# A change to a kernel

A Trainium2 kernel in raw Bass. Each change is traced through the code before it is run; then its result is given, and at the end why.

## The inputs

From the reference program:

~~~python
D_MODEL = 1024
BATCH = 1
SEQ = 256
DEPTH = 1
EPS = 1e-6
GRID_W = 64
D_MIX = D_MODEL
GLA_HEADS = 4
GLA_DK = 64
GLA_DV = 128
GLA_KEY_WIDTH = GLA_HEADS * GLA_DK
GLA_WIDTH = GLA_HEADS * GLA_DV
GLA_GATE_RANK = 16
GLA_GATE_NORM = 16.0
GLA_CHUNK = 64
ATT_HEADS = 8
ATT_KV_HEADS = 2
ATT_HEAD_DIM = 64
ATT_WIDTH = ATT_HEADS * ATT_HEAD_DIM
ATT_KV_WIDTH = ATT_KV_HEADS * ATT_HEAD_DIM
Q_BLOCK = 128
ROPE_THETA = 10000.0
N_GROUPS = 8
EXPERTS_PER_GROUP = 8
N_EXPERTS = N_GROUPS * EXPERTS_PER_GROUP
TOP_K = 2
D_EXPERT = 512
MOE_BLOCK = 128
IN_SIZES = (GLA_KEY_WIDTH, GLA_KEY_WIDTH, GLA_WIDTH, GLA_WIDTH,
            GLA_GATE_RANK, GLA_GATE_RANK,
            ATT_WIDTH, ATT_KV_WIDTH, ATT_KV_WIDTH)
D_IN = 2336
N_MEM = 256
NORM_EPS = 1e-6
NEG_INF = -1e30
MIX_WIDTH = D_MODEL
MOBA_WIDTH = MIX_WIDTH // 2
RET_WIDTH = MIX_WIDTH - MOBA_WIDTH
MOBA_HEAD_DIM = 64
MOBA_HEADS = MOBA_WIDTH // MOBA_HEAD_DIM
MOBA_BLOCK = 256
MOBA_TOPK = 3
MOBA_Q_BLOCK = 32
def setup_inputs(seed=0):
    out = dict(first_inputs(seed))
    for name, value in second_inputs(seed + 1).items():
        if name != "x":
            out[name + "_2"] = value
    return out
def setup_inputs(seed=0):
    import zlib
    import numpy as np
    out = dict(_drawn_inputs(seed))
    spreads = {}
    factors = {'gla_up_fwd_bias': 2.936,
     'gla_out_gain': 3.78,
     'q_norm_gain': 2.859,
     'k_norm_gain': 2.768,
     'b_group': 4.863,
     'b_expert': 5.897,
     'att_out_gain': 4.025,
     'norm2_gain': 2.816}
    for name, (base, spread) in spreads.items():
        noise = np.random.default_rng([zlib.crc32(name.encode()), seed]).standard_normal(out[name].shape)
        drawn = base * np.exp(spread * noise) if base else spread * noise
        out[name] = __import__('jax').numpy.asarray(drawn.astype(out[name].dtype))
    for name, factor in factors.items():
        out[name] = (out[name] * factor).astype(out[name].dtype)
    return out
~~~

## The kernel

This version passes the check below. Parts that the changes do not touch are left out, as marked.

~~~python
from contextlib import ExitStack
import numpy as np
import concourse.bass as bass
from concourse import mybir
F32 = mybir.dt.float32
I32 = mybir.dt.int32
ALU = mybir.AluOpType
ACT = mybir.ActivationFunctionType
AX = mybir.AxisListType
P = 128
SEQ, D = 256, 1024
TT = SEQ // P
KD = D // P
EPS = 1e-6
GLA_H, GLA_DK, GLA_DV, GLA_CHUNK, GLA_RANK = 4, 64, 128, 64, 16
GATE_NORM = 16.0
GQA_H, GQA_KV, HD = 8, 2, 64
NG, EPG, NE, F_EXP = 8, 8, 64, 512
D_IN = 2336
# ... lines 20 to 26 stand in the diff
POST_RING = len(POST_SLOTS)
MOBA_H, RET_H, RET_DK, RET_DV = 8, 4, 64, 128
CROSS_H, CROSS_D = 4, 256
D_FF = 2816
# ... lines 31 to 37 left out
RING, SLOT = 6, 4096
# ... lines 39 to 49 left out
MOE_UNITS = [(part, q) for q in range(BATCH) for part in ("gate", "up", "down")]
assert len(MOE_UNITS) == 2 * RING
def shape_constants():
# ... lines 53 to 83 left out
    at, n = {}, 0
    for name, a in cols.items():
        at[name] = (n, n + a.shape[1])
        n += a.shape[1]
    c1 = np.concatenate([np.asarray(a, f) for a in cols.values()], 1)
# ... lines 89 to 110 left out
def build(nc, t_in, consts, out):
    c1_at, c2_at = consts["c1_at"], consts["c2_at"]
    with ExitStack() as ctx:
        def sb(name, cols, dt=F32):
            return ctx.enter_context(nc.sbuf_tensor(name, [P, cols], dt))
        sems, counted = {}, {}
        for signal, stages in (
# ... lines 118 to 120 left out
                ("tp", "n1 mm mix n2 pm mix2 pc pf"),
                ("Ta", "n1 mm mix n2 pm mix2 pc cmix pf"),
                ("Tv", "n1 mm mix n2 pm mix2 pc cmix pf")):
            base = 0
            for group in stages.split():
                names = group.split("+")
# ... lines 127 to 134 stand in the diff
                    counted[f"{stage}_{signal}"] = ("all_" + signal, base, 1)
                    base += n
        for signal in ("sc", "nm", "exp", "scaled", "ptp", "PT", "pv"):
            for stage, base in (("gqa", 0), ("moba", 8), ("cross", 14)):
                counted[f"{stage}_{signal}"] = ("attention_" + signal, base, 1)
        for signal, name in (("gs_mm", "sc"), ("gs_tp", "ptp"), ("gs_act", "exp"), ("gs_dve", "PT")):
            counted[signal] = ("attention_" + name, 22, 1)
        for signal, base in (("gu_mm", 0), ("down_mm", 4), ("down_fin", 8)):
            counted[signal] = ("ffn_mm", base, 1)
        for signal, name, base in (("w1_second", "late_in0", 0), ("w1_third", "late_in1", 0),
# ... lines 145 to 157 stand in the diff
            if stage in ("p1", "silu11", "p7", "p5", "silu384"):
                return at("gs_act", 5 * i + 1 + ("p1", "silu11", "p7", "p5", "silu384").index(stage))
            if stage == "sums":
                return at("gs_dve", max(4 * i - 2, 1))
            return at("gs_dve", {"mult11": 4 * i + 3, "join": 4 * i + 4, "mult384": 4 * i + 5}[stage] - (i == last))
        for signal in ("moe_g", "moe_gu", "moe_d"):
            counted[signal] = (signal, 1, 1)
        def S(name):
            name = counted.get(name, (name,))[0]
            if name not in sems:
                sems[name] = ctx.enter_context(nc.semaphore(name))
            return sems[name]
        def at(name, value):
            _, base, stride = counted.get(name, (name, 0, 1))
            return S(name), base + stride * value
        ring = sb("ring", RING * SLOT)
        x = sb("x", TT * D).rearrange("p (t d) -> p t d", t=TT)
        xn = sb("xn", TT * D).rearrange("p (t d) -> p t d", t=TT)
        xT_ = sb("xT", KD * SEQ)
        xT = xT_.rearrange("p (k s) -> p k s", k=KD)
        mix_ = sb("mix", TT * D)
        mix = mix_.rearrange("p (t d) -> p t d", t=TT)
        big = sb("big", 6144)
        aux = sb("aux", 8192)
        c1 = sb("c1", consts["c1"].shape[1])
        c2 = sb("c2", KD * SEQ)
        gla_mask = aux[:, 7680:8192].bitcast(I32)
        row_gain = sb("row_gain", 2 * D).rearrange("p (r d) -> p r d", r=2)
# ... lines 186 to 188 left out
        stat = sb("stat", 128)
        rounds_i = sb("rounds_i", 1, I32)
        def C1(name, lo=0, hi=None):
            a, b = c1_at[name]
            return c1[:, a + lo:(b if hi is None else a + hi)]
        def C2(name, lo=0, hi=None):
# ... lines 195 to 197 left out
        bank = [ctx.enter_context(nc.psum_tensor(f"bank{i}", [P, 512], F32)) for i in range(8)]
# ... lines 199 to 264 left out
        proj2 = big[:, :].rearrange("p (t c) -> p t c", t=TT)
# ... lines 266 to 271 left out
        dead = c1_at["cum_f"][0]
# ... lines 273 to 278 left out
        in2_scale = stat[:, 112:114]
        mem_junk = aux[:, 1024:3072].rearrange("p (t d) -> p t d", t=TT)
        att_sq = [mix[:, 0, 0:512], mem_junk[:, 1, 0:512]]
        att_fold = [v[:, 0:P] for v in att_sq]
        att_inv = stat[:, 118:120]
# ... lines 284 to 302 stand in the diff
        ret_g = xn_flat[:, 1024:2048].rearrange("p (t c) -> p t c", t=TT)
        y = mix
        c_qT = big[:, 0:2048].rearrange("p (k s) -> p k s", k=KD)
        ffT = big[:, 0:KF * SEQ].rearrange("p (k s) -> p k s", k=KF)
        down_T = 2 * [aux[:, 3072:6144], aux[:, 0:3072]] + [aux[:, 3072:6144], aux[:, 6144:7680]]
# ... lines 308 to 362 left out
        def down_parts(n):
# ... lines 364 to 366 left out
            rows = [down_S[n][:, P * h * i:P * h * (i + 1)].rearrange("p (k s) -> p k s", k=h) for i in range(4)]
# ... lines 368 to 371 left out
        def product_bank(name, u, t):
            return 2 + u - 2 * t if name == "co" else (2 * u + t) % 4
        def post_slot(u):
            return slot(POST_SLOTS[u % POST_RING])
        def post_wait(eng, u):
            eng.wait_ge(*at(f"w2_in{u % POST_RING}", 32 * (u // POST_RING + 1)))
        block = ctx.enter_context(nc.Block())
        @block.sync
        def _(sp):
# ... lines 381 to 395 left out
            def moe_load(u, expert):
                part, _ = MOE_UNITS[u]
# ... lines 398 to 404 left out
            def moe_slot_free(u, done):
                part, q = MOE_UNITS[u - RING]
# ... lines 407 to 410 left out
            rows = chunks(t_in["w_ckv_2"][0])
# ... lines 412 to 461 left out
            for u, (src, view, signal, value) in enumerate(post):
                if u < POST_RING:
                    part, q = MOE_UNITS[RING + (POST_SLOTS[u] - G2) % RING]
# ... lines 465 to 475 left out
            for n, (t, lo, hi) in enumerate(((0, 0, D), (1, 0, 512), (1, 512, D))):
                sp.wait_ge(*at("ffn_x", n + 1))
                sp.dma_start(out_rows[:, t, lo:hi], x[:, t, lo:hi]).then_inc(S("stored"), 16)
            sp.wait_ge(*at("stored", 16 * 3))
        @block.gpsimd
        def _(pool):
# ... lines 482 to 497 left out
            def rstd(name, n, width, col, ready):
                pool.wait_ge(*at(f"{name}_ss", ready))
                pool.tensor_scalar(stat[:, col:col + n], stat[:, col:col + n], 1.0 / width, EPS, ALU.mult,
                                   ALU.add).then_inc(S("pool_chain"), 1)
                pool_chain[0] += 1
                pool.wait_ge(*at("pool_chain", pool_chain[0]))
                pool.tensor_tensor(stat[:, col:col + n], stat[:, col:col + n], C1("neghalf", 0, n),
                                   ALU.pow).then_inc(S(f"{name}_rstd"), 1)
# ... lines 506 to 515 left out
                rstd_tile("mm", t, 36)
# ... lines 517 to 543 left out
            load(row_gain[:, 0, :], t_in["g_post_mix_2"][0:1, :].to_broadcast([P, D]), "postmix_in")
            for t in range(TT):
                rstd_tile("pm", t, 38)
# ... lines 547 to 556 stand in the diff
            pool.wait_ge(*at("om_x", TT))
            load(row_gain[:, 0, :], t_in["g_post_ffn_2"][0:1, :].to_broadcast([P, D]), "postffn_in")
            for t in range(TT):
# ... lines 560 to 563 left out
            pool.tensor_tensor(stat[:, 117:118], stat[:, 114:115], stat[:, 115:116], ALU.add).then_inc(S("pool_chain"), 1)
            pool.wait_ge(*at("pool_chain", pool_chain[0] + 1))
            pool.tensor_scalar(stat[:, 117:118], stat[:, 117:118], 1.0, EPS, ALU.mult, ALU.add).then_inc(S("pool_chain"), 1)
            pool.wait_ge(*at("pool_chain", pool_chain[0] + 2))
            pool.wait_ge(*at("last_ss", 3))
            pool.tensor_tensor(stat[:, 116:117], stat[:, 116:117], stat[:, 117:118], ALU.add).then_inc(S("pool_chain"), 1)
            pool.wait_ge(*at("pool_chain", pool_chain[0] + 3))
            pool.tensor_tensor(stat[:, 57:58], stat[:, 116:117], C1("neghalf", 0, 1), ALU.pow).then_inc(S("of_rstd"), 1)
        @block.tensor
        def _(pe):
            def transposes(name, src, t, b0=None):
                if b0 is None:
                    pe.wait_ge(*at(f"{name}_n", t + 1))
                    b0 = 4 + 2 * t
                for k in range(KD):
                    i = pe.transpose(bank[b0 + k // 4][:, (k % 4) * P:(k % 4 + 1) * P],
                                     src[:, t, k * P:(k + 1) * P], ident)
                i.then_inc(S(f"{name}_tp"), 1)
# ... lines 582 to 587 left out
            def product(name, lhsT, u, t, w, n=512, third=None, rows=None):
                for k in range(KD):
                    if k == 3 and third:
                        third()
                    a = rows(k, t) if rows else lhsT[:, k, t * P:(t + 1) * P]
                    i = pe.matmul(bank[product_bank(name, u, t)][:, 0:n], a, w[:, k, :],
                                  start=(k == 0), stop=(k == KD - 1))
                i.then_inc(S(f"{name}_mm"), 1)
# ... lines 596 to 602 left out
            def linear_T(name, g, rhsT, j0=0, tiles=slice(0, SEQ), middle=None, free=None):
                w = post_slot(g).rearrange("p (k c) -> p k c", k=KD)
                lo, hi = tiles.start, tiles.stop
# ... lines 606 to 847 left out
            def gla_out(t):
# ... lines 849 to 851 left out
                for r in range(2):
# ... lines 853 to 857 left out
                    parts = [(di, ch) for di in range(2) for ch in (2 * t, 2 * t + 1)
# ... lines 859 to 1013 left out
            def unit_of(g):
                return post_slot(g).rearrange("p (k c) -> p k c", k=KD)
            def post_linear(name, T, lhsT, u, g):
                post_wait(pe, g)
                linear(name, T, lhsT, u, unit_of(g))
            def out_linear(name, T, g, next_T):
                for t in range(TT):
                    wait_T(T, t)
                    for u in range(2):
                        if t == 0:
                            post_wait(pe, g + u)
                        product(name, xT, u, t, unit_of(g + u),
                                third=(lambda: transposes(next_T, xn, 0)) if (t, u) == (1, 1) else None)
# ... lines 1027 to 1029 left out
            def in2_seven(u):
                (b11, b12, b21, b22), (t1, t2, t4) = in2_parts(u)
                s1, s2, s3, s4 = in2_S
                x00, x01, _, x11 = [gs_x[t][j] for t in range(TT) for j in range(2)]
                def block_product(b, left, right, first=True):
                    for k in range(4):
                        i = pe.matmul(in2_bank[u][b][:, 0:SEQ], left[:, k, :], right[:, k, :], start=(first and k == 0),
                                      stop=(k == 3), skip_group_check=not first)
                        if k == 3:
# ... lines 1039 to 1074 stand in the diff
                            if k == KD - 1:
                                i.then_inc(S("in2_mm"), 1)
                            yield
            in2_steps = in2_products()
# ... lines 1079 to 1084 stand in the diff
                if part == 1:
                    pe.wait_ge(*at("ck_ev", 2))
                for half in range(2):
                    for j in range(2):
# ... lines 1089 to 1091 left out
                i.then_inc(S("k_tp"), 1)
                project2(steps)
            pe.wait_ge(*at("rope", 1))
# ... lines 1095 to 1102 left out
            def moba_scores(n):
                if n >= 2:
                    pe.wait_ge(*at("moba_nm", n))
# ... lines 1106 to 1115 left out
            def moba_turn(n):
                pe.wait_ge(*at("moba_scaled", n + 1))
                if n >= 1:
                    pe.wait_ge(*at("moba_PT", n))
# ... lines 1120 to 1122 left out
            def moba_values(pair):
                pe.wait_ge(*at("moba_PT", 2 * pair + 2))
# ... lines 1125 to 1127 left out
                if pair == 1:
                    pe.wait_ge(*at("moba_o", 1))
# ... lines 1130 to 1139 left out
            def mix2_transposes(t):
                pe.wait_ge(*at("mix2_n", t + 1))
                for k in range(4):
                    i = pe.transpose(bank[4 + 2 * t + k // 2][:, (k % 2) * P:(k % 2 + 1) * P], mix[:, t, 512 + k * P:512 + (k + 1) * P], ident)
                i.then_inc(S("mix2_tp"), 1)
            def mix2_rows(k, t):
                if k < 4:
                    return moba_oT[t][:, k * P:(k + 1) * P]
                if k == 4:
                    wait_T("mix2", t)
                return xT[:, k, t * P:(t + 1) * P]
            def ret_scores(r):
                if r == 0:
                    pe.wait_ge(*at("r_T", 2))
                else:
                    pe.wait_ge(*at("ret_decayed", 2))
                for lo, hi, c in ((0, SEQ, 0), (P, SEQ, SEQ)):
                    for odd in range(2):
                        o = 64 * odd
                        i = pe.matmul(bank[6 + odd][:, c:c + hi - lo], r_kT[o:o + 64, r, c // 2:c // 2 + P], r_qT[o:o + 64, r, lo:hi],
                                      start=True, stop=True)
                        if c:
                            i.then_inc(S("ret_sc"), 1)
            pe.wait_ge(*at("m_T", 4))
            for n in range(8):
                if n < 6 and n % 2 == 0:
                    moba_scores(n)
                if n >= 3 and n % 2 == 1:
                    moba_values((n - 3) // 2)
                project2(3)
# ... lines 1170 to 1189 stand in the diff
                        c = t * P if k == 0 else SEQ
# ... lines 1191 to 1209 stand in the diff
                wait_T("pc", t)
                for u in range(2):
                    if t == 0:
                        post_wait(pe, 8 + u)
                    linear_T("cq", 8 + u, xT, 2 * u, slice(t * P, (t + 1) * P),
# ... lines 1215 to 1228 left out
            for j in range(4):
                if j % 2 == 0:
                    post_wait(pe, 12 + j // 2)
# ... lines 1232 to 1247 left out
            def gate_up_products(i):
# ... lines 1249 to 1255 left out
                post_wait(pe, 12 + GU_FIRST + i)
# ... lines 1257 to 1286 left out
            for n in range(4):
                post_wait(pe, G_DOWN + n)
                pe.wait_ge(*at("ff_h", 4 * n + 4))
                pe.wait_ge(*at("down_T", n + 1))
# ... lines 1291 to 1299 left out
            for n in (4, 5):
                post_wait(pe, G_DOWN + n)
                pe.wait_ge(*at("down_T", n + 1))
# ... lines 1303 to 1305 left out
            for part in range(2):
                down_product(4, "P4", part, part + 1)
                down_product(5, "P4", part, part + 1).then_inc(S("down_fin"), 1)
        @block.scalar
        def _(act):
            A = nc.scalar.activation
            act_chain = [0]
            def link(i):
                i.then_inc(S("act_chain"), 1)
                act_chain[0] += 1
                act.wait_ge(*at("act_chain", act_chain[0]))
# ... lines 1317 to 1323 left out
            def evac_T(name, gain=None, dst=xT, tiles=range(TT), b0=(4, 6)):
                for t in tiles:
# ... lines 1326 to 1329 left out
                    else:
                        for k in range(4):
                            i = A(dst[:, k, t * P:(t + 1) * P], src[:, k * P:(k + 1) * P], ACT.Copy,
                                  scale=col_gain[:, gain, k:k + 1])
                    i.then_inc(S(f"{name}_Ta"), 1)
# ... lines 1335 to 1340 stand in the diff
                              ).then_inc(S("colgain_in"), 16)
            act.dma_start(gain_rows[7 * KD:7 * KD + 4, :], t_in["att_out_gain"][0].rearrange("(k p) -> k p", p=P)
                          ).then_inc(S("colgain_in"), 16)
# ... lines 1344 to 1350 left out
            squares("n1", x, 0, mix, lambda t: act.wait_ge(*at(f"x_in{t}", 16)))
            act.dma_start(c1[:, P + 32:], consts["c1"][:, P + 32:]).then_inc(S("c1_rest"), 16)
            act.wait_ge(*at("n1_rstd", 1))
            def in_evac(u):
                c, n = IN_UNITS[u]
                act.wait_ge(*at("in_mm", 2 * u + 1))
                A(proj[:, 0, c:c + n], bank[0][:, 0:n], ACT.Copy, scale=stat[:, 0:1]).then_inc(S("in_ev0"), 1)
            in_evac(0)
            squares("mm", mem, 36, mem_junk, lambda t: act.wait_ge(*at(f"mem_in{t}", 16)))
# ... lines 1360 to 1425 left out
            def silu_gate(t):
                act.wait_ge(*at(f"in_ev{t}", 5))
                A(gla_sg[:, t, :], proj[:, t, C_GG:C_GG + 512], ACT.Silu).then_inc(S("gg_silu"), 1)
# ... lines 1429 to 1437 left out
            for t in range(TT):
# ... lines 1439 to 1442 left out
                A(xn[:, t, :].rearrange("p (k q) -> p q k", k=KD), x[:, t, :].rearrange("p (q k) -> p q k", k=KD), ACT.Copy,
                  scale=stat[:, 4 + t:5 + t]).then_inc(S("n2_n"), 1)
# ... lines 1445 to 1457 left out
            with act.Fori(0, rounds) as c, act.Fori(0, NB) as b:
                it = c * NB + b
                act.wait_ge(*at("moe_selT_tp", it + 1))
                A(sel_gateT, bank[5][:, 0:SEQ], ACT.Copy).then_inc(S("moe_selT"), 1)
                for q in range(BATCH):
# ... lines 1463 to 1471 left out
                    A(eg[:, q % 2, :], bank[q % 2][:, 0:P], ACT.Silu).then_inc(S("moe_e"), 1)
# ... lines 1473 to 1476 left out
                    for m in (0, 2):
                        A(y_batch[TOK * q:TOK * (q + 1), SEQ * m:SEQ * (m + 1)],
                          bank[6 + q % 2][TOK * m:TOK * (m + 1), 0:SEQ], ACT.Copy).then_inc(S("moe_y_a"), 1)
# ... lines 1480 to 1487 left out
            def evac_even(name, n, dst_of, bank_of, scale=1.0):
                for u in range(n):
                    act.wait_ge(*at(f"{name}_mm", 2 * u + 1))
                    A(dst_of(u), bank_of(u), ACT.Copy, scale=scale).then_inc(S(f"{name}_ev0"), 1)
# ... lines 1492 to 1503 stand in the diff
                act.wait_ge(*at("in2_mm", IN2_MM[u] + 1))
                if u == 0:
                    act.wait_ge(*at("in2_scale", 1))
                A(proj2[:, 0, IN2_UNITS[u]:IN2_UNITS[u] + 512], bank[0][:, :], ACT.Copy, scale=in2_scale[:, 0:1]).then_inc(S("in2_ev0"), 1)
            def moba_exp(n):
                act.wait_ge(*at("moba_nm", n + 1))
                t, heads = MOBA_GROUPS[n]
                w = (t + 1) * P
                for j, h in enumerate(heads):
                    c = MOBA_H * t + h
                    p = m_probs[:, n % 2, j * w:(j + 1) * w]
                    i = A(p, p, ACT.Exp, bias=negmax[:, c:c + 1], accum_out=esum[:, c:c + 1])
                i.then_inc(S("moba_exp"), 1)
            in2_evac(0)
            for n in range(4):
                act.wait_ge(*at("k_tp", 1 + n // 2))
# ... lines 1520 to 1549 stand in the diff
            def y_half(name, t):
                for u in range(2):
                    act.wait_ge(*at(f"{name}_mm", 2 * u + t + 1 if name == "down" else 2 * t + u + 1))
                    A(y[:, t, 512 * u:512 * (u + 1)], bank_y(name, u, t)[:, :], ACT.Copy).then_inc(S(f"{name}_ev{t}"), 1)
# ... lines 1554 to 1581 left out
            for j in range(4):
                act.wait_ge(*at("gu_mm", j + 1))
                A(ff_e[:, j % 4, :], bank[j % 4][:, 0:SEQ], ACT.Silu).then_inc(S("ff_silu"), 1)
            def gate_up_rest(i):
                quads = gate_up_buffers(i)[1]
                act.wait_ge(*gs_at("join", i))
                A(quads[:, :, 0, :], quads[:, :, 0, :], ACT.Silu).then_inc(S("gs_act"), 1)
            def gate_up_turned(i):
                j = 2 * (GU_FIRST + i)
                act.wait_ge(*at("gs_tp", i + 1))
                A(ffT[:, j:j + 2, :].rearrange("p k s -> p (k s)"), bank[7][:, :], ACT.Copy).then_inc(S("ff_h"), 2)
            act.wait_ge(*at("ff_h", 4))
            for i in range(GU_SEVEN):
# ... lines 1595 to 1598 left out
                A(p1, gate_up_bank(i, 0), ACT.Copy).then_inc(S("gs_act"), 1)
# ... lines 1600 to 1602 left out
                A(e11, gate_up_bank(i, 0)[:, 0:P], ACT.Silu).then_inc(S("gs_act"), 1)
                act.wait_ge(*at("gs_mm", 7 * i + 4))
                A(p7, gate_up_bank(i, 2), ACT.Copy).then_inc(S("gs_act"), 1)
# ... lines 1606 to 1608 left out
                A(p5, gate_up_bank(i, 3), ACT.Copy).then_inc(S("gs_act"), 1)
# ... lines 1610 to 1612 left out
            A(down_p1, DOWN_BANK["P1"][:, :], ACT.Copy).then_inc(S("down_p1"), 1)
            y_square("down", "of", 56, 0)
            for n, c in enumerate(LAST_PARTS):
                act.wait_ge(*at("down_ev1", n + 1))
                A(xn[:, 1, c], y[:, 1, c], ACT.Square, scale=D ** -0.5, accum_out=stat[:, 114 + n:115 + n]).then_inc(S("last_ss"), 1)
        @block.vector
        def _(dve):
# ... lines 1620 to 1622 left out
            def link(i):
                i.then_inc(S("dve_chain"), 1)
                dve_chain[0] += 1
                dve.wait_ge(*at("dve_chain", dve_chain[0]))
# ... lines 1627 to 1702 left out
            def gla_keys(i4):
                di, r = i4 // 2, i4 % 2
                dve.wait_ge(*at("sum_exp", 2 * di + 2))
                last = slice(63, 128, 64) if di == 0 else slice(0, 128, 64)
# ... lines 1707 to 1966 left out
            V.memset(stat[:, 121:122], 0.0).then_inc(S("moe_x"), 1)
# ... lines 1968 to 1974 left out
                        i = V.tensor_scalar(dst_of(u), bank_of(u), scale, None, ALU.mult)
                    i.then_inc(S(f"{name}_ev1"), 1)
            def two_chunks(dst, j):
# ... lines 1978 to 1990 stand in the diff
                def joined(dst, b, s, a):
                    return V.scalar_tensor_tensor(dst, in2_bank[u][b][:, 0:SEQ], s, a, ALU.mult, ALU.add)
                if part == "P6":
                    dve.wait_ge(*at("in2_mm", IN2_MM[u] + 2))
                    dve.wait_ge(*at("in2_ev0", IN2_EV[0][u] + 1))
                    joined(c12, 1, r[0], c12)
                    joined(c21, 1, r[1], c21).then_inc(S("in2_ev1"), 1)
                elif part == "P5":
                    dve.wait_ge(*at("in2_mm", IN2_MM[u] + 4))
                    dve.wait_ge(*at("in2_ev1", IN2_EV[1][u] + 1))
                    joined(c22, 2, r[1], c21).then_inc(S("in2_ev1"), 1)
                elif part == "P7":
                    dve.wait_ge(*at("in2_mm", IN2_MM[u] + 5))
                    dve.wait_ge(*at("in2_ev1", IN2_EV[1][u] + 2))
                    joined(c22, 3, r[1], c22).then_inc(S("in2_ev1"), 1)
                elif part == "P3":
                    dve.wait_ge(*at("in2_mm", IN2_MM[u] + 6))
                    joined(c12, 2, r[0], c12).then_inc(S("in2_ev1"), 1)
                else:
                    dve.wait_ge(*at("in2_mm", IN2_MM[u] + 7))
                    joined(c21, 3, r[1], c21).then_inc(S("in2_ev1"), 1)
            for t in range(TT):
                dve.wait_ge(*at("pm_Ta", t + 1))
                dve.wait_ge(*at("pm_Tv", t + 1))
            s1, s2, s3, s4 = in2_S
            V.tensor_tensor(s3, gs_x[0][0], gs_x[1][0], ALU.subtract)
# ... lines 2017 to 2023 stand in the diff
                    dve.wait_ge(*at("in2_scale", 2))
# ... lines 2025 to 2031 stand in the diff
                            .to_broadcast([P, TT, nh, hw]) for f in ("cos", "sin"))
                tmp = [rope_tmp[:, n, :, 0:nh * hw].rearrange("p t (h d) -> p t h d", d=hw) for n in range(4)]
# ... lines 2034 to 2039 stand in the diff
                t, heads = MOBA_GROUPS[n]
                w, c = (t + 1) * P, MOBA_H * t + heads[0]
                dve.wait_ge(*at("moba_sc", n + 1))
# ... lines 2043 to 2047 left out
                V.tensor_reduce(negmax[:, c:c + 2 * len(heads) - 1:2], p, AX.X, ALU.max, negate=True
                                ).then_inc(S("moba_nm"), 1)
            def moba_scale(n):
# ... lines 2051 to 2053 left out
                dve.wait_ge(*at("moba_exp", n + 1))
# ... lines 2055 to 2059 left out
            def moba_PT(n):
                dve.wait_ge(*at("moba_ptp", n + 1))
                if n >= 2:
                    dve.wait_ge(*at("moba_pv", n // 2 * 2))
                V.tensor_copy(m_probsT[n % 2], bank[4][:, :]).then_inc(S("moba_PT"), 1)
            def moba_output(t):
                dve.wait_ge(*at("moba_pv", 2 if t == 0 else 6))
                V.tensor_copy(moba_oT[t], bank[5][:, :]).then_inc(S("moba_o"), 1)
# ... lines 2068 to 2072 left out
            def ret_decay(h):
                dve.wait_ge(*at("ret_sc", h + 1))
                V.tensor_tensor(r_scores[:, h, :], bank[6 + h % 2][:, 0:W], C2("decay", h * W, (h + 1) * W), ALU.mult
# ... lines 2076 to 2092 stand in the diff
            moba_max(1)
# ... lines 2094 to 2127 stand in the diff
                                r_square[:, t, :].rearrange("p (h d) -> p h d", h=RET_H), AX.X, ALU.add).then_inc(S("ret_ss"), 1)
# ... lines 2129 to 2135 stand in the diff
                ro = ret_o[:, t, :].rearrange("p (h d) -> p h d", h=RET_H)
                link(V.tensor_tensor(ro, ro, stat[:, 40 + RET_H * t:40 + RET_H * (t + 1)].unsqueeze(2)
                                     .to_broadcast([P, RET_H, RET_DV]), ALU.mult))
                dve.wait_ge(*at("rg_silu", t + 1))
                V.tensor_tensor(mix[:, t, 512:1024], ret_o[:, t, :], ret_g[:, t, :], ALU.mult).then_inc(S("mix2_n"), 1)
# ... lines 2141 to 2149 left out
            def add_normed(of, col, signal, t, parts=1):
                dve.wait_ge(*at(f"{of}_rstd", t + 1))
                for n in range(parts):
                    c = slice(n * D // parts, (n + 1) * D // parts)
                    V.scalar_tensor_tensor(x[:, t, c], y_gained[:, c], stat[:, col + t:col + t + 1], x[:, t, c],
                                           ALU.mult, ALU.add).then_inc(S(signal), 1)
# ... lines 2156 to 2201 left out
            def down_sums(n):
# ... lines 2203 to 2208 left out
                b11, b12, b21, b22 = w[:, 0, :, 0, :], w[:, 0, :, 1, :], w[:, 1, :, 0, :], w[:, 1, :, 1, :]
# ... lines 2210 to 2212 left out
                V.tensor_tensor(t4, b21, t2, ALU.subtract).then_inc(S("down_T"), 1)
# ... lines 2214 to 2311 left out
def kernel(**inputs):
# ... lines 2313 to 2321 left out
    c1, c1_at, c2, c2_at, mask = shape_constants()
# ... lines 2323 to 2328 left out
~~~

## The check

Each version is built for the chip and then run in the instruction-level simulator with its race detector on. The run must end, and the outputs must be finite and agree with the reference within bounds. A version can fail by a data race, a semaphore race, a deadlock, NaN or inf, wrong values, a read of memory that it has not written, or a refusal by the build. The simulator fills memory that was never written with NaN and refuses most reads of bytes that still belong to an earlier tile.

## Change 1, to the kernel above

~~~diff
--- before.py
+++ after.py
@@ -20,7 +20,8 @@
 C_GQ, C_GK, C_GV, C_GG, C_Z, C_AQ, C_AK, C_AV = 0, 256, 512, 1024, 1536, 1568, 2080, 2208
 D_IN2 = 3072
 C_MQ, C_MK, C_MV, C_RQ, C_RK, C_RV, C_RG = 0, 512, 1024, 1536, 1792, 2048, 2560
-IN2_UNITS = [C_MQ, C_MK, C_MV, C_RQ, C_RV, C_RG]
+IN2_UNITS = [C_MQ, C_MK, C_MV, C_RQ, C_RG, C_RV]
+IN2_SEVEN = (1, 2, 3, 4, 5)
 MOBA_GROUPS = [(0, (0, 2, 4, 6)), (0, (1, 3, 5, 7)), (1, (0, 2)), (1, (1, 3)), (1, (4, 6)), (1, (5, 7))]
 POST_SLOTS = (2, 3, 4, 5, 0)
 POST_SCRATCH = 1
@@ -127,8 +128,11 @@
                 for i, stage in enumerate(names):
                     counted[f"{stage}_{signal}"] = ("all_" + signal, base + i + 1 - len(names), len(names))
                 base += (1 if group == "gqa" else TT) * len(names)
-        for signal, counts in (("mm", (10, 4, 22, 4, 4, 4)), ("ev0", (5, 2, 8, 2, 2, 2)),
-                               ("ev1", (5, 2, 14, 2, 2, 2))):
+        def in2_count(seven, plain):
+            return [sum(seven if v in IN2_SEVEN else plain for v in range(u)) for u in range(7)]
+        IN2_MM, IN2_EV = in2_count(7, 2), (in2_count(2, 1), in2_count(5, 1))
+        for signal, counts in (("mm", (10, 4, IN2_MM[6], 4, 4, 4)), ("ev0", (5, 2, IN2_EV[0][6], 2, 2, 2)),
+                               ("ev1", (5, 2, IN2_EV[1][6], 2, 2, 2))):
             base = 0
             for stage, n in zip("in out in2 out2 cq co".split(), counts):
                 if (stage, signal) != ("out", "ev0"):
@@ -145,13 +149,17 @@
                                    ("w2_in3", "late_in0", 16), ("w2_in4", "late_in1", 16)):
             counted[signal] = (name, base, 1)
         FIRST_QUARTERS = ("w1_first", "w1_second", "w1_third", "w1_in0")
-        counted["in2_T"], counted["down_T"] = ("down_T", 0, 1), ("down_T", 2, 1)
-        IN2_MM = (0, 2, 9, 16, 18, 20, 22)
-        IN2_EV = ((0, 1, 3, 5, 6, 7, 8), (0, 1, 6, 11, 12, 13, 14))
+        counted["in2_T"], counted["down_T"] = ("down_T", 0, 1), ("down_T", 4 * len(IN2_SEVEN), 1)
+        def in2_sum(u, part):
+            return at("in2_T", 4 * IN2_SEVEN.index(u) + 1 + ("t1", "t2", "b12", "t4").index(part))
+        def in2_joined(u, part):
+            return at("in2_ev1", IN2_EV[1][u] + 1 + ("P6", "P5", "P7", "P3", "P4").index(part))
         def in2_ready(eng, t, n):
             eng.wait_ge(*at(f"in2_ev{t}", IN2_EV[t][n]))
-            if t == 0 and n >= 2:
-                eng.wait_ge(*at("in2_ev1", IN2_EV[1][min(n, 3)]))
+            if t == 0:
+                seven = [u for u in IN2_SEVEN if u < n]
+                if seven:
+                    eng.wait_ge(*in2_joined(seven[-1], "P3"))
         counted["k_tp"], counted["att_sq"] = ("att_sum", TT, 1), ("gqa_sq", TT, 1)
         def gs_at(stage, i):
             last = GU_SEVEN - 1
@@ -284,19 +292,21 @@
         memT = c2[:, :].rearrange("p (k s) -> p k s", k=KD)
         post_scratch = slot(POST_SCRATCH)
         in2_S = [aux[:, 2048 + 512 * m:2560 + 512 * m].rearrange("p (k s) -> p k s", k=4) for m in range(4)]
-        in2_T = {1: [post_scratch[:, 1024 * m:1024 * (m + 1)] for m in range(3)],
-                 2: [mix_[:, 0:1024], mix_[:, 1024:2048], c1[:, dead:dead + D]]}
-        in2_bank = {1: bank[0:4], 2: [bank[0], bank[1], bank[6], bank[7]]}
+        in2_T = {1: [post_scratch[:, 1024 * m:1024 * (m + 1)] for m in range(3)]}
+        in2_T[2] = in2_T[4] = [mix_[:, 0:1024], mix_[:, 1024:2048], c1[:, dead:dead + D]]
+        in2_T[3] = in2_T[5] = [row_gain[:, 1, :], aux[:, 6144:7168], aux[:, 7168:8192]]
+        in2_bank = {1: bank[0:4], 5: [bank[0], bank[2], bank[1], bank[3]]}
+        in2_bank[2] = in2_bank[3] = in2_bank[4] = [bank[0], bank[1], bank[6], bank[7]]
         m_qT = post_scratch[:, 0:1024].rearrange("p (r s) -> p r s", r=4)
         m_kT = post_scratch[:, 1024:2048].rearrange("p (r s) -> p r s", r=4)
         m_probs = post_scratch[:, 2048:3072].rearrange("p (i c) -> p i c", i=2)
         m_probsT = [post_scratch[:, 3072:3584], post_scratch[:, 3584:4096]]
         moba_oT = [proj2[:, t, C_MQ:C_MQ + 512] for t in range(TT)]
-        r_qT = aux[:, 2048:2560].rearrange("p (r s) -> p r s", r=2)
-        r_kT = aux[:, 2560:3072].rearrange("p (r s) -> p r s", r=2)
+        r_qT = mix[:, 0, 0:512].rearrange("p (r s) -> p r s", r=2)
+        r_kT = mix[:, 1, 0:512].rearrange("p (r s) -> p r s", r=2)
         probs2 = aux[:, 3072:3584].rearrange("p (i c) -> p i c", i=2)
         probsT2 = aux[:, 3584:4096].rearrange("p (i c) -> p i c", i=2)
-        r_scores = aux[:, 6144:7680].rearrange("p (h c) -> p h c", h=RET_H)
+        r_scores = post_scratch[:, 0:1536].rearrange("p (h c) -> p h c", h=RET_H)
         r_square = post_scratch[:, 2048:3072].rearrange("p (t c) -> p t c", t=TT)
         rope_tmp = xn_flat.rearrange("p (n t c) -> p n t c", n=4, t=TT)
         ret_o = xn_flat[:, 0:1024].rearrange("p (t c) -> p t c", t=TT)
@@ -547,10 +557,10 @@
                 pool.wait_ge(*at("pm_rstd", t + 1))
                 pool.tensor_tensor(in2_scale[:, t:t + 1], stat[:, 38 + t:39 + t], stat[:, 6 + t:7 + t], ALU.mult
                                    ).then_inc(S("in2_scale"), 1)
-            pool.wait_ge(*at("x_final", TT))
+            for t in range(TT):
+                rstd("ret", RET_H, RET_DV, 40 + RET_H * t, t + 1)
+            pool.wait_ge(*at("in2_mm", IN2_MM[6]))
             load(row_gain[:, 1, :], t_in["g_post_cross_2"][0:1, :].to_broadcast([P, D]), "postcross_in")
-            for t in range(TT):
-                rstd("ret", RET_H, RET_DV, 40 + RET_H * t, t + 1)
             for t in range(TT):
                 rstd_tile("om", t, 48)
                 rstd_tile("pc", t, 50)
@@ -1039,36 +1049,43 @@
                             i.then_inc(S("in2_mm"), 1)
                         if k % 2 == 1:
                             yield
+                last = u - 1 in IN2_SEVEN
                 pe.wait_ge(*at("in2_ev0", IN2_EV[0][u]))
                 yield from block_product(0, x00, b11)
-                pe.wait_ge(*at("in2_ev1", 1 if u == 1 else 2))
-                pe.wait_ge(*at("in2_T", u))
+                if u == 5:
+                    pe.wait_ge(*at("moba_nm", 6))
+                else:
+                    pe.wait_ge(*(in2_joined(u - 1, "P6") if last else at("in2_ev1", IN2_EV[1][u])))
+                pe.wait_ge(*in2_sum(u, "t2"))
                 yield from block_product(1, s2, t2)
                 pe.wait_ge(*at("in2_ev0", IN2_EV[0][u] + 1))
                 yield from block_product(0, x01, b21, False)
                 if u == 2:
                     pe.wait_ge(*at("ck_ev", 4))
+                elif last:
+                    pe.wait_ge(*in2_joined(u - 1, "P3"))
                 yield from block_product(2, s1, t1)
+                pe.wait_ge(*in2_sum(u, "b12"))
+                if last and u != 2:
+                    pe.wait_ge(*in2_joined(u - 1, "P4"))
                 yield from block_product(3, s3, b12)
-                pe.wait_ge(*at("in2_ev1", IN2_EV[1][u] + 2))
+                pe.wait_ge(*in2_joined(u, "P5"))
                 yield from block_product(2, s4, b22, False)
-                pe.wait_ge(*at("in2_ev1", IN2_EV[1][u] + 3))
+                pe.wait_ge(*in2_joined(u, "P7"))
+                pe.wait_ge(*in2_sum(u, "t4"))
                 yield from block_product(3, x11, t4, False)
             def in2_products():
                 for u in range(6):
                     post_wait(pe, u)
-                    if u in in2_T:
+                    if u in IN2_SEVEN:
                         yield from in2_seven(u)
                         continue
                     w = unit_of(u)
                     for t in range(TT):
                         if u == 0:
                             wait_T("pm", t)
-                        elif u == 3:
-                            pe.wait_ge(*at("in2_ev0", IN2_EV[0][3]))
-                            pe.wait_ge(*at("in2_ev1", IN2_EV[1][2] + 1))
                         else:
-                            pe.wait_ge(*at(f"in2_ev{t}", IN2_EV[t][u]))
+                            pe.wait_ge(*(in2_joined(u - 1, "P6") if t else at("in2_ev0", IN2_EV[0][u])))
                         for k in range(KD):
                             i = pe.matmul(bank[t][:, :], xT[:, k, t * P:(t + 1) * P], w[:, k, :], start=(k == 0),
                                           stop=(k == KD - 1))
@@ -1079,6 +1096,7 @@
             def project2(n):
                 for _ in range(n):
                     next(in2_steps)
+            IN2_STEPS = 6 * 16 - 2 * len(IN2_SEVEN)
             project2(16)
             pe.wait_ge(S("moe_v_ev"), rounds * NB + 1)
             for part, steps in enumerate((11, 9)):
@@ -1170,20 +1188,36 @@
                 if 1 <= n < 7:
                     moba_turn(n - 1)
                 project2(2)
-                if n == 5:
+                if n == 6:
                     pe.wait_ge(*at("rope", 2))
+                    pe.wait_ge(*in2_joined(4, "P4"))
                     for w, c0 in enumerate((C_RQ, C_RK)):
                         for r in range(2):
                             for t in range(TT):
                                 i = pe.transpose(bank[6 + w][:, r * SEQ + t * P:r * SEQ + (t + 1) * P],
                                                  proj2[:, t, c0 + r * P:c0 + (r + 1) * P], ident)
                         i.then_inc(S("r_tp"), 1)
-                if n >= 6:
-                    ret_scores(n - 6)
+            ret_scores(0)
+            project2(IN2_STEPS - 84)
+            ret_scores(1)
             project2(4)
+            def out2_rows(t, u, lo, hi):
+                for k in range(lo, hi):
+                    if (t, u, k) == (1, 1, 5):
+                        transposes("pc", xn, 0)
+                    i = pe.matmul(bank[product_bank("out2", u, t)][:, :], mix2_rows(k, t), unit_of(6 + u)[:, k, :],
+                                  start=(k == 0), stop=(k == KD - 1))
+                if hi == KD:
+                    i.then_inc(S("out2_mm"), 1)
+            post_wait(pe, 6)
+            pe.wait_ge(*at("moba_o", 1))
+            pe.wait_ge(*at("in2_ev0", IN2_EV[0][6]))
+            out2_rows(0, 0, 0, 4)
             pe.wait_ge(*at("ret_decayed", RET_H))
             for t in range(TT):
-                in2_ready(pe, t, 5)
+                in2_ready(pe, t, 6)
+                if t == 0:
+                    continue
             for t in range(TT):
                 for h in range(RET_H):
                     for k in range(t + 1):
@@ -1191,19 +1225,17 @@
                         i = pe.matmul(bank[6 + t][:, h * P:(h + 1) * P], r_scores[:, h, c:c + P],
                                       proj2[:, k, C_RV + h * P:C_RV + (h + 1) * P], start=(k == 0), stop=(k == t))
                 i.then_inc(S("ret_o"), 1)
-            project2(6)
+            post_wait(pe, 7)
+            out2_rows(0, 1, 0, 4)
             mix2_transposes(0)
-            project2(2)
-            for t in range(TT):
-                in2_ready(pe, t, 6)
-                pe.wait_ge(*at("moba_o", t + 1))
-                for u in range(2):
-                    if t == 0:
-                        post_wait(pe, 6 + u)
-                    if (t, u) == (0, 1):
-                        mix2_transposes(1)
-                    product("out2", xT, u, t, unit_of(6 + u), third=(lambda: transposes("pc", xn, 0)) if (t, u) == (1, 1) else None,
-                            rows=mix2_rows)
+            pe.wait_ge(*at("moba_o", 2))
+            out2_rows(1, 0, 0, 4)
+            out2_rows(0, 0, 4, KD)
+            out2_rows(0, 1, 4, KD)
+            out2_rows(1, 1, 0, 4)
+            mix2_transposes(1)
+            out2_rows(1, 0, 4, KD)
+            out2_rows(1, 1, 4, KD)
             def out2_gone(b):
                 pe.wait_ge(*at(f"out2_ev{b % 2}", b // 2 + 1))
             for t in range(TT):
@@ -1335,6 +1367,8 @@
             act.dma_start(c1[:, 0:P + 32], consts["c1"][:, 0:P + 32]).then_inc(S("c1_in"), 16)
             act.dma_start(gain_rows[0:KD, :], t_in["norm1_gain"][0].rearrange("(k p) -> k p", p=P)
                           ).then_inc(S("firstgain_in"), 16)
+            act.wait_ge(*at("clock_in", 1))
+            A(stat[:, 127:128], xn[:, 0, 0:1], ACT.Copy)
             for r, name in enumerate(("g_pre_mix_2", "g_mem_2", "g_pre_cross_2", "g_pre_ffn_2",
                                       "norm2_gain", "final_gain")):
                 act.dma_start(gain_rows[KD * (r + 1):KD * (r + 2), :], (t_in[name] if name == "final_gain" else t_in[name][0]).rearrange("(k p) -> k p", p=P)
@@ -1492,12 +1526,14 @@
             def two_chunks(dst, j):
                 return dst[:, 2 * j:2 * j + 2, :].rearrange("p k s -> p (k s)")
             squares("pm", x, 38, mix, lambda t: act.wait_ge(*at("x_final", t + 1)))
-            def in2_seven(u):
+            def in2_first(u):
                 c, r = IN2_UNITS[u], [in2_scale[:, t:t + 1] for t in range(TT)]
                 act.wait_ge(*at("in2_scale", 2))
                 act.wait_ge(*at("in2_mm", IN2_MM[u] + 1))
                 A(proj2[:, 0, c + SEQ:c + 2 * SEQ], in2_bank[u][0][:, 0:SEQ], ACT.Copy, scale=r[0])
                 A(proj2[:, 1, c:c + SEQ], in2_bank[u][0][:, 0:SEQ], ACT.Copy, scale=r[1]).then_inc(S("in2_ev0"), 1)
+            def in2_second(u):
+                c, r = IN2_UNITS[u], [in2_scale[:, t:t + 1] for t in range(TT)]
                 act.wait_ge(*at("in2_mm", IN2_MM[u] + 3))
                 A(proj2[:, 0, c:c + SEQ], in2_bank[u][0][:, 0:SEQ], ACT.Copy, scale=r[0]).then_inc(S("in2_ev0"), 1)
             def in2_evac(u):
@@ -1520,30 +1556,38 @@
                 A(c_kT[:, 2 * n:2 * n + 2, :].rearrange("p k s -> p (k s)"), bank[6 + n % 2][:, :], ACT.Copy
                   ).then_inc(S("ck_ev"), 1)
                 if n == 1:
-                    in2_seven(1)
-            in2_seven(2)
+                    in2_first(1)
+                    in2_second(1)
+            in2_first(2)
+            in2_second(2)
             for r in range(2):
                 act.wait_ge(*at("m_tp", r + 1))
                 A(two_chunks(m_qT, r), bank[2 + r][:, :], ACT.Copy, scale=HD ** -0.5).then_inc(S("m_T"), 1)
             moba_exp(0)
             moba_exp(1)
-            in2_evac(3)
-            for n in range(2, 6):
-                moba_exp(n)
-            in2_evac(4)
+            in2_first(3)
+            in2_second(3)
+            moba_exp(2)
+            moba_exp(3)
+            in2_first(4)
+            moba_exp(4)
+            in2_second(4)
+            moba_exp(5)
+            in2_first(5)
             act.wait_ge(*at("r_tp", 1))
             A(two_chunks(r_qT, 0), bank[6][:, :], ACT.Copy).then_inc(S("r_T"), 1)
-            in2_evac(5)
+            in2_second(5)
+            act.wait_ge(*at("rope", 2))
+            def gate(t):
+                in2_ready(act, t, 5)
+                A(ret_g[:, t, :], proj2[:, t, C_RG:C_RG + 512], ACT.Silu).then_inc(S("rg_silu"), 1)
+            for t in range(TT):
+                gate(t)
             for t in range(TT):
                 act.wait_ge(*at("ret_o", t + 1))
                 A(r_square[:, t, :], bank[6 + t][:, :], ACT.Square).then_inc(S("ret_sq"), 1)
                 A(ret_o[:, t, :], bank[6 + t][:, :], ACT.Copy).then_inc(S("ret_oc"), 1)
-            act.wait_ge(*at("rope", 2))
-            def gate(t):
-                in2_ready(act, t, 6)
-                A(ret_g[:, t, :], proj2[:, t, C_RG:C_RG + 512], ACT.Silu).then_inc(S("rg_silu"), 1)
-            for t in range(TT):
-                gate(t)
+            for t in range(TT):
                 act.wait_ge(*at("mix2_tp", t + 1))
                 A(xT[:, 4:6, t * P:(t + 1) * P], bank[4 + 2 * t][:, 0:2 * P].rearrange("p (k s) -> p k s", k=2), ACT.Copy
                   ).then_inc(S("mix2_Ta"), 1)
@@ -1978,13 +2022,20 @@
                 return dst[:, 2 * j:2 * j + 2, :].rearrange("p k s -> p (k s)")
             evac_T("pm", 1)
             scaled("fin", x, 6, row_gain[:, 1, :], x, "x_final")
-            def in2_sums(u):
+            def in2_sums(u, *parts):
                 (b11, b12, b21, b22), (t1, t2, t4) = in2_parts(u)
-                post_wait(dve, u)
-                link(V.tensor_tensor(t1, b12, b11, ALU.subtract))
-                link(V.tensor_tensor(t2, b22, t1, ALU.subtract))
-                V.tensor_tensor(b12, b22, b12, ALU.subtract)
-                V.tensor_tensor(t4, b21, t2, ALU.subtract).then_inc(S("in2_T"), 1)
+                for part in parts:
+                    if part == "t1":
+                        post_wait(dve, u)
+                        V.tensor_tensor(t1, b12, b11, ALU.subtract).then_inc(S("in2_T"), 1)
+                    elif part == "t2":
+                        dve.wait_ge(*in2_sum(u, "t1"))
+                        V.tensor_tensor(t2, b22, t1, ALU.subtract).then_inc(S("in2_T"), 1)
+                    elif part == "b12":
+                        V.tensor_tensor(b12, b22, b12, ALU.subtract).then_inc(S("in2_T"), 1)
+                    else:
+                        dve.wait_ge(*in2_sum(u, "t2"))
+                        V.tensor_tensor(t4, b21, t2, ALU.subtract).then_inc(S("in2_T"), 1)
             def in2_seven(u, part):
                 c, r = IN2_UNITS[u], [in2_scale[:, t:t + 1] for t in range(TT)]
                 c12, c21, c22 = proj2[:, 0, c + SEQ:c + 2 * SEQ], proj2[:, 1, c:c + SEQ], proj2[:, 1, c + SEQ:c + 2 * SEQ]
@@ -2017,7 +2068,7 @@
             link(V.tensor_tensor(s1, gs_x[1][0], gs_x[1][1], ALU.add))
             link(V.tensor_tensor(s2, s1, gs_x[0][0], ALU.subtract))
             V.tensor_tensor(s4, gs_x[0][1], s2, ALU.subtract)
-            in2_sums(1)
+            in2_sums(1, "t1", "t2", "b12", "t4")
             def in2_evac(u):
                 dve.wait_ge(*at("in2_mm", IN2_MM[u] + 2))
                 if u == 0:
@@ -2025,7 +2076,7 @@
                 V.tensor_scalar(proj2[:, 1, IN2_UNITS[u]:IN2_UNITS[u] + 512], bank[1][:, :], in2_scale[:, 1:2], None, ALU.mult
                                 ).then_inc(S("in2_ev1"), 1)
             dve.wait_ge(*at("c2_in", 16))
-            def rope(c0, nh, hw, name):
+            def rope(c0, nh, hw, name, between=None):
                 v = proj2[:, :, c0:c0 + nh * HD].rearrange("p t (h d) -> p t h d", d=HD)
                 lo, hi = v[:, :, :, 0:hw], v[:, :, :, hw:2 * hw]
                 cos, sin = (C2(f"{name}_{f}").rearrange("p (t d) -> p t d", t=TT).unsqueeze(2)
@@ -2034,6 +2085,8 @@
                 for n, (a, b) in enumerate(((lo, cos), (hi, sin), (hi, cos), (lo, sin))):
                     i = V.tensor_tensor(tmp[n], a, b, ALU.mult)
                 link(i)
+                if between:
+                    between()
                 link(V.tensor_tensor(lo, tmp[0], tmp[1], ALU.subtract))
                 V.tensor_tensor(hi, tmp[2], tmp[3], ALU.add).then_inc(S("rope"), 1)
             def moba_max(n):
@@ -2076,17 +2129,24 @@
                                 ).then_inc(S("ret_decayed"), 1)
             in2_evac(0)
             dve.wait_ge(*at("pm_ss", TT))
-            in2_sums(2)
-            for part in ("P6", "P5", "P7", "P3", "P4"):
+            in2_sums(2, "t1", "t2", "b12", "t4")
+            in2_seven(1, "P6")
+            in2_sums(3, "t1")
+            for part in ("P5", "P7", "P3"):
                 in2_seven(1, part)
+            dve.wait_ge(*at("k_tp", 2))
+            in2_sums(3, "t2")
+            in2_seven(1, "P4")
             for t in range(TT):
                 in2_ready(dve, t, 2)
             rope(C_MQ, 2 * MOBA_H, 8, "moba")
             in2_seven(2, "P6")
+            in2_sums(3, "b12")
             for r in range(2):
                 dve.wait_ge(*at("m_tp", 3 + r))
                 V.tensor_copy(two_chunks(m_kT, r), bank[4 + r][:, :]).then_inc(S("m_T"), 1)
             in2_seven(2, "P5")
+            in2_sums(3, "t4")
             in2_seven(2, "P7")
             moba_max(0)
             in2_seven(2, "P3")
@@ -2094,34 +2154,53 @@
             in2_seven(2, "P4")
             moba_scale(0)
             moba_scale(1)
+            in2_seven(3, "P6")
             moba_PT(0)
+            in2_sums(4, "t1")
             moba_max(2)
+            in2_sums(4, "t2")
+            in2_seven(3, "P5")
             moba_PT(1)
             moba_max(3)
             moba_scale(2)
+            in2_seven(3, "P7")
             moba_output(0)
+            in2_seven(3, "P3")
+            in2_sums(4, "b12")
+            in2_seven(3, "P4")
             moba_PT(2)
-            in2_evac(3)
+            in2_sums(4, "t4")
             moba_scale(3)
             moba_max(4)
+            in2_seven(4, "P6")
             moba_PT(3)
             moba_max(5)
             moba_scale(4)
-            dve.wait_ge(*at("rope", 1))
-            for t in range(TT):
-                in2_ready(dve, t, 4)
-            rope(C_RQ, 2 * RET_H, 32, "ret")
+            in2_seven(4, "P5")
+            in2_sums(5, "t1")
+            in2_seven(4, "P7")
+            in2_sums(5, "t2")
             moba_PT(4)
             moba_scale(5)
+            dve.wait_ge(*at("rope", 1))
+            for t in range(TT):
+                in2_ready(dve, t, 4)
+            rope(C_RQ, 2 * RET_H, 32, "ret", lambda: in2_seven(4, "P3"))
+            in2_seven(4, "P4")
+            in2_sums(5, "b12", "t4")
             dve.wait_ge(*at("r_tp", 2))
             V.tensor_copy(two_chunks(r_kT, 0), bank[7][:, :]).then_inc(S("r_T"), 1)
+            in2_seven(5, "P6")
             moba_PT(5)
+            in2_seven(5, "P5")
             ret_decay(0)
             ret_decay(1)
-            in2_evac(4)
+            in2_seven(5, "P7")
             moba_output(1)
+            in2_seven(5, "P3")
             ret_decay(2)
             ret_decay(3)
+            in2_seven(5, "P4")
             for t in range(TT):
                 dve.wait_ge(*at("ret_sq", t + 1))
                 V.tensor_reduce(stat[:, 40 + RET_H * t:40 + RET_H * (t + 1)],
@@ -2129,7 +2208,6 @@
             for t in range(TT):
                 if t == 1:
                     mix2_evac(0)
-                    in2_evac(5)
                 dve.wait_ge(*at("ret_oc", t + 1))
                 dve.wait_ge(*at("ret_ss", t + 1))
                 dve.wait_ge(*at("ret_rstd", t + 1))
~~~

### Trace

1. The hunks, in order.
 - `IN2_UNITS` swaps C_RV and C_RG. `IN2_SEVEN = (1, 2, 3, 4, 5)` is new.
 - `IN2_MM` and `IN2_EV` are computed, the base of `down_T` moves, and `in2_sum` and `in2_joined` appear.
 - Views: `in2_T[3..5]` use `mix_`, dead `c1`, `row_gain[:, 1]` and `aux[6144:8192]`. `in2_bank[5]` is banks 0, 2, 1, 3. `r_qT` and `r_kT` move to `mix`, `r_scores` to `post_scratch`.
 - Pool: the ret rstd comes earlier, and the post-cross load waits for `in2_mm`.
 - PE: waits of `in2_seven`, `IN2_STEPS`, r transposes at n == 6, `ret_scores` after the loop, split `out2_rows`.
 - ACT: a one-column copy of `xn`, `in2_first`/`in2_second`, gates before the ret evacuation.
 - DVE: `in2_sums` by part, `between` in `rope`, and a new order of sums, joins and moba steps.

2. Counters. A plain unit makes 2 `in2_mm` increments, a seven-product unit 7, so `IN2_MM` = 0, 2, 9, 16, 23, 30, 37. `IN2_EV[0]` = 0, 1, 3, 5, 7, 9, 11 and `IN2_EV[1]` = 0, 1, 6, 11, 16, 21, 26. Each seven-product unit gives two ACT and five DVE increments, which agrees. `in2_T` gets 4 per unit, 20 in all, and `down_T` starts at 20. The part order t1, t2, b12, t4 is the DVE's order in every unit, and no unit's parts overtake another's. The numbering holds.

3. Do the reused scratch views clash? `in2_sums(4, "t1")` writes `mix_[:, 0:1024]`, last read by unit 2's product into bank index 2. The DVE has by then passed `in2_seven(2, "P4")`, which waits for all seven products of unit 2. The unit 5 sums reuse unit 3's views only after `in2_seven(3, "P4")`. `r_qT` and `r_kT` land in `mix` after `r_tp`, which PE issues after every product of unit 4. `r_scores` overwrites `m_qT` and part of `m_kT` only after `ret_sc`, later in PE order than `moba_scores`. These close.

4. Who else holds `aux[6144:8192]`? The cross keys may be there; `dve.wait_ge(*at("k_tp", 2))` stands before `in2_sums(3, "t2")`. Other occupants are in lines left out, so nothing is concluded there.

5. PE step budget. A plain unit yields once per k over two tiles, 16 steps. A seven-product unit yields after k = 1 and k = 3 of each product, 14 steps. Units end at steps 16, 30, 44, 58, 72, 86. The old generator had 16 + 14 + 14 + 3·16 = 92 steps, of which `project2(4)`, `(6)` and `(2)` came after the loop. So 80 were consumed by the loop's end. The new tail takes `IN2_STEPS - 84` = 2 and then 4, again 80 + 6 = 86. The loop takes 3 + 2 per n, 40 in all. Printed calls before it give 16 + 11 + 9 = 36, so four lie in lines left out. Wherever they are, the position entering n = 7 is at most 75.

6. First trips, with the hidden four placed before the loop. At n = 0, steps 41 to 45 need `in2_joined(2, "P5")` and `"P7"`, which the DVE does before `moba_max(0)`. At n = 1, steps 46 to 48, turn 0, then 49 and 50: step 49 needs `in2_ev0` 6 from `in2_first(3)`, which ACT reaches after exps 0 and 1. Both of those maxima are available. These advance.

7. Middle trip, n = 4. Steps 61 to 63: step 63 needs `in2_ev0` 8, set by `in2_first(4)` after step 60. Turn 3 needs `moba_scaled` 4. On the DVE, `in2_seven(3, "P4")`, `moba_PT(2)` and `moba_scale(3)` need only step 58, turn 2, `moba_pv` 2 and exp 4. At n = 5, `moba_values(1)` needs PT 4. The DVE passes `in2_seven(4, "P6")`, which needs `in2_mm` 25, reached at step 62. No cycle here.

8. Trip n = 6. Steps 71 to 73, turn 5, steps 74 and 75. Steps 73 and 74 are unit 5's first product, so `in2_mm` becomes 31. Step 75 is only k = 0 and 1 of the second product, into bank 2 after `moba_nm` 6. Then PE waits for `rope` 2 and `in2_joined(4, "P4")`. The DVE reaches both, since unit 4 ended at step 72. Both r transposes issue.

9. Trip n = 7. Does anything release its first wait? The loop body begins with `moba_values((n - 3) // 2)`, so pair = 2, and its first printed line is `pe.wait_ge(*at("moba_PT", 2 * pair + 2))`, a wait for 6. Only then comes `project2(3)`, whose first step, 76, completes the second product.

10. The sixth `moba_PT` increment comes from `moba_PT(5)`. The new DVE order is the `r_kT` copy, `in2_seven(5, "P6")`, `moba_PT(5)`. The P6 branch executes `dve.wait_ge(*at("in2_mm", IN2_MM[u] + 2))`, that is 32. `block_product` increments only at k == 3, so 32 arrives at step 76. Its other wait, `in2_ev0` 10, is met: `in2_first(5)` needs only 31.

11. Could something else break the circle? Only PE products raise `in2_mm`, and the base that `at` adds does not alter the difference of one. The unseen part of `moba_values` follows its wait. If any of the four unseen steps lay there, or in any later place, PE would be further back, not ahead. The Trainium skill's tensor-engine page lets that engine pull LDWEIGHTS ahead while matmuls keep program order, so step 76's matmuls cannot overtake the wait. The cycle is PE waits for PT 6, DVE waits for `in2_mm` 32, PE would issue it next.

12. Remaining places. The ACT `gate` after `rope` 2 writes `ret_g` over rope scratch no longer read, since the `rope` increment follows the last use. `out2_rows` starts banks 2 and 0 after the loop. `stat[:, 127:128]` written from `xn` waits on `clock_in`, whose producer is left out. None of these precedes the stall in a way that the printed lines show to fail.

13. Weighing: the circle in steps 9 to 11 depends on program order and exact counts, not timing, so it should occur on every schedule. PE is expected to stop at n = 7 with the DVE stopped in unit 5's P6, and the forecast is a deadlock.

Verdict before the run: it deadlocks (chance of passing: 4 in 100).

### Result

The version deadlocked.

~~~text
DeadlockException: Deadlock detected!
simulate(): machine quiescent with 45 timeline(s) still parked — deadlock:
  core 0 I-1966: parked on SemWait { wait: SyncWait { sync_type: semaphore, id: 197, ant_name: Some("attention_PT"), wait_mode: sem_ge_imm, wait_value: Some(14), wait_reg: None }, receive_overhead_ns: 29 }
  core 0 I-297: parked on SemWait { wait: SyncWait { sync_type: semaphore, id: 110, ant_name: Some("all_mm"), wait_mode: sem_ge_imm, wait_value: Some(51), wait_reg: None }, receive_overhead_ns: 0 }
  core 0 I-3371: parked on SemWait { wait: SyncWait { sync_type: semaphore, id: 110, ant_name: Some("all_mm"), wait_mode: sem_ge_imm, wait_value: Some(47), wait_reg: None }, receive_overhead_ns: 8 }
[cut]
~~~

## Trying a fix

Steps 9 to 11 found this. `attention_PT` 14 is base 8 plus PE's wait for 6; `all_mm` 47 and 51 are, likely over base 14, `in2_mm` 33 and 37, equally stalled. The cut message omits the DVE's 46. `moba_PT(5)` must precede P6.

~~~diff
--- before.py
+++ after.py
@@ -2191,6 +2191,6 @@
             dve.wait_ge(*at("r_tp", 2))
             V.tensor_copy(two_chunks(r_kT, 0), bank[7][:, :]).then_inc(S("r_T"), 1)
+            moba_PT(5)
             in2_seven(5, "P6")
-            moba_PT(5)
             in2_seven(5, "P5")
             ret_decay(0)
~~~

`moba_PT(5)` needs turn 5 and the values of pair 1, both issued before n = 7, so PE passes its wait and step 76 raises `in2_mm` to 32. P5 then needs step 80, P7 step 82 and P3 step 84, each reachable in PE order. No count changes. The risk is a later fault hidden so far, above all another user of the reused `aux` or `row_gain` bytes in lines left out. Chance of passing: 83 in 100.

The patched version passed the check.

The run confirms that `moba_PT(5)` ahead of unit 5's P6 removes the deadlock, and that no fault behind it fails this check; the patched version was not run on a chip. The patch cures the fault and adds no wait. It changes only the order of that one join and `moba_PT(5)`. Base 14 for `in2_mm` follows from printed lines: in the `counted` loop `in` takes 10 and `out` takes 4 before `in2`. The printed code shows no second place to mend.

## Why change 1 failed

An increment must not be queued behind a wait that its own waiter has still to satisfy. The rule comes from the code: both engines run in program order, and each side's next step lies behind the other's. The Trainium skill's hang page lists unsatisfiable semaphore waits as a cause of hangs, so a chip would hang too; not run.

Before the change `moba_PT(5)` followed the `r_kT` copy directly, and the evacuation of unit 5 came later in the DVE's order.

The trace in hindsight. The forecast was right. Steps 9 and 10 decided it, and both hold.

The step positions in steps 5 to 9 rest on left-out lines for four of the 80 steps. Step 11 handles this soundly: any later placement leaves PE further back. ACT's parked wait, the third product of unit 5, supports the count: ACT reaches `in2_second(5)` only past `in2_first(5)` and `r_tp` 1. So the first product of unit 5 and the first r transposes had been issued.

Step 4's question about other holders of `aux` stayed open on left-out lines. The patched version keeps those views and passed the simulator.

To carry over. When products are interleaved in steps with another phase on PE, write down the step reached at each PE wait. Then check that the instruction releasing that wait, on whatever engine, is not queued behind one that needs a later step, directly or through a third engine.
